# A change to a kernel

A Trainium2 kernel in raw Bass. Each change is traced through the code before it is run; then its result is given, and at the end why.

## The inputs

From the reference program:

~~~python
D_MODEL = 1024
BATCH = 1
SEQ = 256
DEPTH = 2
GRID_W = 64
CTX_LEN = 256
HEAD_DIM = 64
ATTN_SCALE = HEAD_DIM ** -0.5
BLOCK = 128
N_MIX_HEADS = D_MODEL // HEAD_DIM
A_HEADS = N_MIX_HEADS // 2
A_KV_HEADS = A_HEADS // 4
A_WINDOW = 128
B_HEADS = N_MIX_HEADS - A_HEADS
NA_KH_MAX = 8
NA_KW = 16
NA_QCOLS = 16
NA_KCOLS = 32
C_HEADS = D_MODEL // (2 * HEAD_DIM)
C_VDIM = 2 * HEAD_DIM
ROPE_THETA = 10000.0
ROPE_AXIS_DIM = HEAD_DIM // 2
FF_DIM = 256 * math.ceil(8 * D_MODEL / (3 * 256))
N_EXPERTS = 8
TOP_K = 2
EXPERT_FF = 7 * D_MODEL // 2
LN_EPS = 1e-5
N_EVEN = (DEPTH + 1) // 2
N_ODD = DEPTH // 2
DN_ALPHA = (2 * DEPTH) ** 0.25
DN_BETA = (8 * DEPTH) ** -0.25
MASK_VALUE = -1e30
A_Q = A_HEADS * HEAD_DIM
A_KV = A_KV_HEADS * HEAD_DIM
B_W = B_HEADS * HEAD_DIM
AB_SPLITS = [A_Q, A_Q + A_KV, A_Q + 2 * A_KV, A_Q + 2 * A_KV + B_W, A_Q + 2 * A_KV + 2 * B_W]
AB_IN = A_Q + 2 * A_KV + 3 * B_W
AB_OUT = A_Q + B_W
C_QK = C_HEADS * 2 * HEAD_DIM
~~~

The reference program's inputs, by name, type and shape:

~~~text
x: float32 [1, 256, 1024]
c: float32 [1, 1024]
ctx: float32 [1, 256, 1024]
c_ctx: float32 [1024]
w_mod: float32 [2, 1024, 6144]
b_mod: float32 [2, 6144]
ln_g: float32 [2, 2, 1024]
ln_b: float32 [2, 2, 1024]
w_in_ab: float32 [1, 1024, 2304]
w_out_ab: float32 [1, 1024, 1024]
sink_a: float32 [1, 8]
rpb_b: float32 [1, 8, 15, 31]
w_in_c: float32 [1, 1024, 3072]
w_out_c: float32 [1, 1024, 1024]
lam_c: float32 [1, 4, 64]
subln_c: float32 [1, 128]
w_ffn_up: float32 [1, 1024, 5632]
w_ffn_down: float32 [1, 2816, 1024]
w_router: float32 [1, 1024, 8]
w_exp_up: float32 [1, 8, 1024, 7168]
w_exp_down: float32 [1, 8, 3584, 1024]
~~~

## The kernel

This version passes the check below. Parts that the changes do not touch are left out, as marked.

~~~python
import math
from contextlib import ExitStack
import numpy as np
import concourse.bass as bass
from concourse import mybir
F32 = mybir.dt.float32
F32R = mybir.dt.float32r
U32 = mybir.dt.uint32
I32 = mybir.dt.int32
ALU = mybir.AluOpType
ACT = mybir.ActivationFunctionType
AX = mybir.AxisListType
P = 128
D = 1024
KT = D // P
# ... lines 16 to 54 left out
NS = 3
BIG = 2 * P
SLOTS = BIG + NS * LANE
# ... lines 58 to 63 left out
M_FIRST = M_SLOT + NS * NI
# ... lines 65 to 96 left out
def item_constants():
# ... lines 98 to 114 left out
    cm[:, M_3N:M_3N + NE] = NS * n[:NE]
# ... lines 116 to 118 left out
    for j in range(NS):
        cm[:, M_SLOT + j * NI:M_SLOT + (j + 1) * NI] = NS * n + j
    return cm
def trunk(nc, x, ctx_in, vecs, consts, item_consts, w_mod, ln_g, ln_b, w_in_ab, w_out_ab, sink_a, rpb, w_in_c,
          w_out_c, lam_c, subln, w_up, w_down, w_router, w_eup, w_edown, out):
    ctx = ExitStack()
    with ctx:
# ... lines 126 to 161 left out
        S = sb("S", [P, 2, 4, 512], F32, R0 + 58 * K)
# ... lines 163 to 174 left out
        GATE = sb("GATE", [P, 2, D], F32, R0 + 64 * K)
# ... lines 176 to 179 left out
        NST = EFT // 4
        up_order = [(0, 0), (0, 1), ("big", 0), (0, 2), (0, 3), (1, 0), ("big", 1), (1, 1),
                    (1, 2), (1, 3), ("big", 2), (2, 0), (2, 1), (2, 2), ("big", 3), (2, 3)]
        UPI = NS * NST
# ... lines 184 to 209 left out
        FS = sb("FS", [P, KT, NS * LANE], F32, 0)
# ... lines 211 to 224 left out
        YG = sb("YG", [P, 4, 512], F32, 0)
# ... lines 226 to 229 left out
        GS = sb("GS", [P, NS, EFT, LANE], F32, R0 + 40 * K)
        o = R0 + 40 * K + 4 * NS * EFT * LANE
# ... lines 232 to 234 left out
        SSIL = sb("SSIL", [P, NS, P], F32, o); o += 4 * NS * P
# ... lines 236 to 244 left out
        YS = sb("YS", [P, NS, 512], F32, o)
        YSH = sb("YSH", [P, NS, 512], F32R, o); o += 6144
# ... lines 247 to 277 left out
        CHOICE = SR[0:NC, 320:320 + (NS + 1) * NI]
# ... lines 279 to 281 left out
        PS = ctx.enter_context(nc.psum_tensor("PS", [P, 8, 512], F32))
# ... lines 283 to 315 left out
        for st in range(FT // 2):
# ... lines 317 to 461 left out
        s_gev = sem("gathered_modulated")
# ... lines 463 to 484 left out
        s_yg = sem("expert_out_gated")
        s_back01 = sem("back_made_zero_or_one")
        s_yh = sem("gated_out_hi_ready")
        s_ylo = sem("weighted_out_lo_ready")
# ... lines 489 to 625 left out
        def unit_at(st, j, i):
            if isinstance(i, int) and st < 2:
                return ((0, 0), (1, 0), (0, 1), (0, 2), (1, 1), (1, 2)).index((st, j))
            return NS * st + j
        def sum_bank(n):
            return 5 - n % 2
        def small_used(who, what, st, h, i):
            if isinstance(i, int):
                return s_sused, i * SPI + (SPI + small_at1.index(order1.index((who, what, st, h))) + 1)
            return s_sused, i * SPI + (SPI + small_at.index(order.index((who, what, st, h))) + 1)
# ... lines 636 to 756 left out
        def _(pe):
# ... lines 758 to 765 left out
            def mod_columns(u):
                pe.wait_ge(s_modrow, u + 1)
                bank, at = column_place(u)
                for h in range(2):
                    last = nc.tensor.transpose(PS[:, bank, at + h * P:at + (h + 1) * P], mod_row(u)[:, h, :], ident)
                last.then_inc(s_modcol, 1)
            def mod_chunk(m):
                u, q = divmod(m, MQ)
                bank, at = mod_place(u)
# ... lines 775 to 778 left out
                for k in range(2):
                    for j in range(4):
                        last = mm(PS[j * LANE:(j + 1) * LANE, bank, at:at + 256], ST[:, 2 * q + k, :], w[:, k, j, :],
# ... lines 782 to 839 left out
            def h_halves():
                for n, b in enumerate(ln_blocks(0)):
# ... lines 842 to 847 left out
                    for dt in range(KT):
                        bank, at = half_place(1, turn, dt)
                        last = nc.tensor.transpose(PS[:, bank, at + j * P:at + (j + 1) * P],
# ... lines 851 to 853 left out
            def turn_latents(n):
# ... lines 855 to 859 left out
                for dt in range(KT):
                    bank, at = half_place(2, 0, dt)
                    last = nc.tensor.transpose(PS[:, bank, at + n * P:at + (n + 1) * P],
# ... lines 863 to 865 left out
            def turn_context(part):
# ... lines 867 to 871 left out
                for dt in range(4 * part, 4 * part + 4):
                    bank, at = half_place(2, 1, dt)
                    for j in range(2):
                        last = nc.tensor.transpose(PS[:, bank, at + j * P:at + (j + 1) * P],
# ... lines 876 to 1178 left out
            def router():
# ... lines 1180 to 1210 left out
                mm(PS[0:1, 4, 0:NI], CM[0:NC, M_E:M_E + 1], CHOICE[:, NS * NI:], start=True, stop=True).then_inc(s_bte, 1)
# ... lines 1212 to 1214 left out
                n = (NS + 1) * NI
                mm(PS[0:1, 3, 32:32 + n], CM[0:NC, M_C:M_C + 1], CHOICE, start=True, stop=True)
                mm(PS[0:1, 3, 72:72 + NS * NI], CM[0:NC, M_E:M_E + 1], CHOICE[:, 0:NS * NI], start=True,
                   stop=True).then_inc(s_tb, 1)
            def gather_small(dt):
                for b in range(2):
                    last = mm(PS[:, 7 if dt < 4 else 6, dt % 4 * NS * LANE:(dt % 4 + 1) * NS * LANE],
                              X[:, 2 + b, dt * P:(dt + 1) * P], SEL[:, b, BIG:SLOTS], start=(b == 0), stop=(b == 1))
                if dt % 4 == 3:
                    last.then_inc(s_gsm, 1)
            def gather_big(dt):
                for b in range(2):
                    last = mm(PS[:, dt // 2, dt % 2 * BIG:(dt % 2 + 1) * BIG], X[:, 2 + b, dt * P:(dt + 1) * P],
                              SEL[:, b, 0:BIG], start=(b == 0), stop=(b == 1))
                if dt % 2 == 1:
                    last.then_inc(s_gat, 2)
            def gather(i, dt):
                if dt >= 2:
                    pe.wait_ge(s_gev, i * KT + (dt - 1))
                for b in range(2):
                    last = mm(PS[:, 7 if dt % 2 == 0 else 1, 0:SLOTS], X[:, 2 + b, dt * P:(dt + 1) * P],
                              SEL[:, b, 0:SLOTS], start=(b == 0), stop=(b == 1))
                last.then_inc(s_gat, 1)
            def scatter_split(bank, b, n, start, last_half=False):
                hi = YAH[:, n, :] if n < 2 else YSH[:, n - 2, :]
                lo = YLB[:, n, :] if last_half else YLO[:, n, :] if n < 4 else YLX[:, :]
                at = BACKR[:, n, b * P:(b + 1) * P]
                mm(PS[:, bank, :], at, hi, start=start, stop=False)
                return mm(PS[:, bank, :], at, lo, start=False, stop=(n == 1 + NS))
            def scatter_half(b, bank, last_half):
                for n in range(2 + NS):
                    last = scatter_split(bank, b, n, n == 0, last_half)
                last.then_inc(s_sc2, 1)
            def scatter_last(sources):
                for bank, b in ((7, 0), (1, 1)):
                    for n in sources:
                        if n == 1 + NS:
                            mm(PS[:, bank, :], BACKR[:, n, b * P:(b + 1) * P].bitcast(F32), YS[:, n - 2, :], start=False,
# ... lines 1253 to 1259 stand in the diff
                pe.wait_ge(s_ln, ln_before[3])
                pe.wait_ge(s_gate, 12)
                for dt in range(KT):
                    gather_small(dt)
                def phases(i):
                    first = isinstance(i, int)
                    def big_up(st, kq):
# ... lines 1267 to 1272 stand in the diff
                        for g in range(2):
                            if kq == 0 and st >= 1:
                                pe.wait_ge(s_bmul if g else s_bsil, i * (2 * NST) + 2 * st)
                            if kq == 0 and st == 0 and g:
                                if first:
                                    pe.wait_ge(s_gev, KT)
                                    pe.wait_ge(s_fev, KT // 2)
                                else:
                                    pe.wait_ge(s_ylo, i * 10 - 1)
                            for k in range(2):
                                kt = kq * 2 + k
                                for s in range(2):
                                    sl = slice(s * P, (s + 1) * P)
                                    last = mm3(PS[:, 2 * g + s, :], HE[:, kt, sl], LE[:, kt, sl],
                                               wh[:, k, g, :], wl[:, k, g, :], kt == 0, kt == KT - 1)
                        last.then_inc(s_bused, 1)
                    def small_up(st, j, kq):
                        n = unit_at(st, j, i)
                        q = (order1 if first else order).index((j, "u", st, kq))
                        if kq == 0:
                            if n >= 2:
                                pe.wait_ge(s_sev, i * UPI + (n - 1))
                            elif not first:
                                pe.wait_ge(s_ylo, i * 10 - 3)
                        if n == 0:
                            if first:
                                pe.wait_ge(s_gfs, kq // 2 + 1)
                            else:
                                pe.wait_ge(s_gev, i * KT + (2 * kq + 2))
                        pe.wait_ge(*expert_landed(q, i))
                        w = expert_raw(q).rearrange("p (k a n) -> p k a n", k=2, a=4)
                        for k in range(2):
                            kt = 2 * kq + k
                            for a in range(4):
                                last = mm(PS[a * LANE:(a + 1) * LANE, sum_bank(n), 0:256],
                                          FS[:, kt, j * LANE:(j + 1) * LANE], w[:, k, a, :],
# ... lines 1309 to 1318 left out
                    def big_turn(st, s):
# ... lines 1320 to 1325 left out
                        elif not first:
# ... lines 1327 to 1342 left out
                    def big_down(nh, st):
                        n = nh * NST + st
                        a = 4 * NST + n
                        pe.wait_ge(s_tl, i * (2 * NST) + (n + 1))
                        if n == 0:
                            pe.wait_ge(s_bsil, i * (2 * NST) + 2 * NST)
                        pe.wait_ge(s_blo, i * BPI + (BPI + a + 1))
                        wh, wl = kview("m", BH[:, a % 2, :]), kview("m", expert_low(big_place(a, i)))
                        for k in range(4):
                            for s in range(2):
                                sl = slice(s * P, (s + 1) * P)
                                last = mm3(PS[:, 2 * nh + s, :], TH[:, n % 2, k, sl], TL[:, n % 2, k, sl],
                                           wh[:, k, :], wl[:, k, :], st == 0 and k == 0, st == NST - 1 and k == 3)
                        last.then_inc(s_bused, 1)
                    def small_down(nh, st, j, more):
                        q = order.index((j, "d", st, nh))
                        if nh == 0:
                            pe.wait_ge(s_smul, i * UPI + (NS * st + j + 1))
                            if st == 0 and j < 2:
                                pe.wait_ge(s_sev, i * UPI + (UPI - 1 + j))
                            if st == 0 and j == 2:
                                pe.wait_ge(s_bga, i * (2 * NST) + 2 * NST - 1)
                        elif st == 0:
                            pe.wait_ge(s_ylo, i * 10 + (1, 2, 5)[j])
                        pe.wait_ge(*expert_landed(q, i))
                        w = kview("m", expert_raw(q))
                        for k in range(4):
                            last = mm(PS[k * LANE:(k + 1) * LANE, 4 + j, :], GS[:, j, st * 4 + k, :], w[:, k, :],
                                      start=(st == 0), stop=(st == NST - 1))
                        last.then_inc(s_sused, 1)
                    def up_head():
                        for kq in range(4):
                            small_up(0, 0, kq)
                        pe.wait_ge(s_selb, 1)
                        for dt in range(4):
                            gather_big(dt)
                        small_up(1, 0, 0)
# ... lines 1380 to 1389 stand in the diff
                        small_up(0, 1, 1)
                        big_up(0, 2)
                        small_up(0, 1, 2)
                        small_up(0, 1, 3)
                        small_up(0, 2, 0)
                        small_turn(2)
                        big_up(0, 3)
                        small_up(0, 2, 1)
                        small_up(0, 2, 2)
                        big_up(1, 0)
                        small_up(0, 2, 3)
                        big_turn(0, 0)
                        small_up(1, 1, 0)
                        small_turn(3)
                        big_turn(0, 1)
                        big_up(1, 1)
                        small_up(1, 1, 1)
                        back_turn(0)
                        small_up(1, 1, 2)
                        small_up(1, 1, 3)
                        big_up(1, 2)
                        small_up(1, 2, 0)
                        small_turn(4)
                        back_turn(1)
                        small_up(1, 2, 1)
                        big_up(1, 3)
                        small_up(1, 2, 2)
                        small_up(1, 2, 3)
                    def up():
                        if first:
                            up_head()
                        for st in range(2 if first else 0, NST):
                            n = NS * st
                            small_up(st, 0, 0)
                            small_up(st, 0, 1)
                            if st >= 1:
                                small_turn(n - 1)
                            big_up(st, 0)
                            small_up(st, 0, 2)
                            if st == 0 and not first:
                                pe.wait_ge(s_ylo, i * 10)
# ... lines 1431 to 1438 left out
                            big_up(st, 1)
                            small_up(st, 1, 1)
                            if st == 0 and not first:
# ... lines 1442 to 1449 left out
                            big_up(st, 2)
# ... lines 1451 to 1456 left out
                            big_up(st, 3)
                            small_up(st, 2, 3)
                    def down(more):
                        for st in range(NST):
                            small_down(0, st, 0, more)
                            small_down(0, st, 1, more)
                            if st == 0:
                                small_turn(UPI - 1)
                            big_down(0, st)
                            if st == 0:
                                big_turn(NST - 1, 0)
                                big_turn(NST - 1, 1)
                            small_down(0, st, 2, more)
                        for st in range(NST):
                            small_down(1, st, 0, more)
                            small_down(1, st, 1, more)
                            big_down(1, st)
                            if st < WITH2:
                                small_down(1, st, 2, more)
                            if st == 1:
                                pe.wait_ge(s_back01, i + 1)
                                pe.wait_ge(s_ylo, i * 10 + 5)
                                scatter_half(0, 7, False)
                            if st == 2:
                                scatter_half(1, 0, False)
                            if more and st in GATHERS:
                                if st == min(GATHERS):
                                    pe.wait_ge(s_sel, i + 2)
                                    pe.wait_ge(s_selb, i + 2)
                                    pe.wait_ge(s_myd, i * 4 + 2)
                                for dt in GATHERS[st]:
                                    gather(i + 1, dt)
                        for st in range(WITH2, NST):
                            small_down(1, st, 2, more)
                            if more:
                                for dt in TRAILING[st]:
# ... lines 1493 to 1504 stand in the diff
                last_i = last_load(pe)
                phases(0)[0]()
                with pe.Fori(0, last_i) as i:
                    phases(i)[1](True)
                    phases(i + 1)[0]()
                phases(last_i)[1](False)
            project(0)
            attention0()
            project_out(0)
            h_halves()
            ffn()
            project(1)
            attention1()
            project_out(1)
            h_router()
            router()
            experts()
        @block.scalar
        def _(act):
            fn = nc.scalar.activation
            done = [0]
            def split(upto):
                for c in range(done[0], min(upto, C_MOE)):
                    act.wait_ge(*landed("weight", c))
                    if c >= 2:
                        act.wait_ge(*used[c - 2])
                    fn(WH[:, c % 2, 0:width(c)], raw("weight", c)[:, 0:width(c)], ACT.Copy).then_inc(s_hi, 1)
                    done[0] = c + 1
            act.wait_ge(s_vtc, 1)
            for s in range(2):
                fn(ST[:, :, s], VT[:, 96 + 8 * s:104 + 8 * s], ACT.Silu).then_inc(s_silu, 1)
            def mod_row_out(u):
                bank, at = mod_place(u)
                act.wait_ge(s_modused, MQ * u + MQ)
                fn(mod_row(u), PS[:, bank, at:at + 256].rearrange("p (h q) -> p h q", h=2), ACT.Copy)\
                    .then_inc(s_modrow, 1)
# ... lines 1541 to 1699 left out
            def modulate(h, turn, dts):
                l, seg = h // 2, 3 * (h % 2)
                half, toks = half_tokens(h, turn)
                for dt in dts:
                    act.wait_ge(s_hps, h_before[h] + turn * KT + min(dt // 2 * 2 + 2, KT))
                    bank, at = half_place(h, turn, dt)
                    fn(F[:, dt, toks], PS[:, bank, at:at + CTX], ACT.Identity,
# ... lines 1707 to 1773 left out
                if i + 2 < len(units):
                    product_hi(i + 2)
                if i in (2, 4):
                    mod_row_out(MOD_PRE + MOD_ATT + i // 2 - 1)
                if i == DU + 3:
                    mod_row_out(MOD_LAST)
            root_table()
            norm_latents()
            mixer(1)
            h_router()
            act.wait_ge(s_lp, 1)
            fn(LSUM[:, :], PS[:, 4, 0:SEQ], ACT.Copy).then_inc(s_ll, 1)
            act.wait_ge(s_gx, 1)
            fn(EXD, DIF, ACT.Exp).then_inc(s_ge, 1)
            gates(3)
            act.wait_ge(*used[C_MOE - 1])
            def gathered(i, dt):
                act.wait_ge(s_gat, i * KT + (dt + 1))
                ps = PS[:, 7 if dt % 2 == 0 else 1, 0:SLOTS]
                shift, scale = MODC[:, 1, 24 + dt, 0:1], MODC[:, 1, 32 + dt, 0:1]
                fn(FE[:, dt, :], ps[:, 0:BIG], ACT.Identity, bias=shift, scale=scale)
                fn(FS[:, dt, :], ps[:, BIG:SLOTS], ACT.Identity, bias=shift, scale=scale).then_inc(s_gev, 1)
            def gathered_hi(i, kh):
                if not isinstance(i, int):
                    act.wait_ge(s_bused, i * BPI + (kh - 1))
                act.wait_ge(s_gev, i * KT + 4 * (kh + 1))
                half = slice(4 * kh, 4 * kh + 4)
                fn(HE[:, half, :], FE[:, half, :], ACT.Copy).then_inc(s_heh, 1)
            def out_hi(j, nh, i):
                if nh == 0:
                    act.wait_ge(s_back01, i + 1)
                if j == "big":
                    act.wait_ge(s_bused, i * BPI + (4 * NST + (nh + 1) * NST))
                    for s in range(2):
                        fn(YAH[:, s, :], PS[:, 2 * nh + s, :], ACT.Identity, bias=SM[:, 373:374],
                           scale=SLOTW(s)).then_inc(s_y, 1)
                else:
# ... lines 1811 to 1817 stand in the diff
            for dt in range(KT):
                act.wait_ge(s_gsm, dt // 4 + 1)
                last = fn(FS[:, dt, :], PS[:, 7 if dt < 4 else 6, dt % 4 * NS * LANE:(dt % 4 + 1) * NS * LANE],
                          ACT.Identity, bias=MODC[:, 1, 24 + dt, 0:1], scale=MODC[:, 1, 32 + dt, 0:1])
                if dt % 4 == 3:
                    last.then_inc(s_gfs, 1)
            act.wait_ge(*expert_landed(big_at1[0], 0))
            fn(BH[:, 0, :], expert_raw(big_at1[0]), ACT.Copy).then_inc(s_bhi, 1)
            for kh in range(2):
                for dt in (4 * kh, 4 * kh + 1):
                    act.wait_ge(s_gat, 4 * kh + 2)
                    fn(FE[:, dt, :], PS[:, dt // 2, dt % 2 * BIG:(dt % 2 + 1) * BIG], ACT.Identity,
                       bias=MODC[:, 1, 24 + dt, 0:1], scale=MODC[:, 1, 32 + dt, 0:1]).then_inc(s_gev, 2)
                act.wait_ge(s_fev, 2 * kh + 2)
                gathered_hi(0, kh)
            last_i = last_load(act)
            def phases(i):
                def big_hi(a):
                    act.wait_ge(*expert_landed(big_place(a, i), i))
                    if a >= 2 or not isinstance(i, int):
                        act.wait_ge(s_bused, i * BPI + (a - 1))
                    fn(BH[:, a % 2, :], expert_raw(big_place(a, i)), ACT.Copy).then_inc(s_bhi, 1)
                def big_silu(st):
                    act.wait_ge(s_bused, i * BPI + (4 * st + 4))
                    if st >= 1:
                        act.wait_ge(s_bmul, i * (2 * NST) + 2 * st)
                    for s in range(2):
                        fn(MT[:, s, :], PS[:, s, :], ACT.Silu).then_inc(s_bsil, 1)
                def big_copy(st, s):
                    act.wait_ge(s_btp, i * (2 * NST) + (2 * st + s + 1))
                    fn(GA[:, 4 * st:4 * st + 4, s * P:(s + 1) * P],
                       PS[:, big_turn_bank(st, s), :].rearrange("p (k q) -> p k q", k=4), ACT.Copy).then_inc(s_bga, 1)
                def big_product_hi(n):
                    st = n % NST
                    act.wait_ge(s_bused, i * BPI + (4 * NST + max(n - 1, 0)))
                    if n < NST:
                        act.wait_ge(s_bga, i * (2 * NST) + (2 * st + 2))
                    fn(TH[:, n % 2, :, :], GA[:, 4 * st:4 * st + 4, :], ACT.Copy).then_inc(s_th, 1)
                def small_copy(st, j):
                    n = unit_at(st, j, i)
                    act.wait_ge(*small_used(j, "u", st, 3, i))
# ... lines 1859 to 1906 left out
                        small_copy(st, 0)
                        if st >= 1:
                            big_copy(st - 1, 1)
                        big_hi(4 * st + 2)
                        small_silu(st, 0)
                        big_hi(4 * st + 3)
                        if st == 1:
                            back_copy(0)
                        if st == 2:
                            back_copy(2)
                        small_copy(st, 1)
                        big_hi(4 * st + 4)
                        small_silu(st, 1)
                        if st == 1:
                            back_copy(1)
                        big_silu(st)
                        small_copy(st, 2)
                    big_product_hi(0)
                def down(more):
                    for nh in range(2):
                        for st in range(NST):
                            n = nh * NST + st
                            if (nh, st) == (1, 0):
                                for j in (0, 1, "big", 2):
                                    out_hi(j, 0, i)
                            if n + 1 < 2 * NST:
                                big_hi(4 * NST + n + 1)
                            if n == 0:
                                small_silu(NST - 1, 2)
                                big_copy(NST - 1, 0)
                                big_copy(NST - 1, 1)
                            if n + 1 < 2 * NST:
                                big_product_hi(n + 1)
                            if more and nh == 1 and st in GATHERS and st < NST - 1:
                                if st == min(GATHERS):
                                    act.wait_ge(s_sc2, i * 4 + 2)
# ... lines 1943 to 1949 stand in the diff
                    out_hi(0, 1, i)
                    out_hi(1, 1, i)
# ... lines 1952 to 1961 stand in the diff
            phases(0)[0]()
            with act.Fori(0, last_i) as i:
                phases(i)[1](True)
                phases(i + 1)[0]()
            phases(last_i)[1](False)
            for n in range(2):
                act.wait_ge(s_var, 11 + n)
                fn(SQ[:, n:n + 1], SV[:, n:n + 1], ACT.Sqrt).then_inc(s_std, 1)
        @block.vector
        def _(dve):
            v = nc.vector
            done = [0]
            chain = [0]
            term = [0]
            chain_sem = [s_dve]
            def link(ins):
                ins.then_inc(chain_sem[0], 1)
                chain[0] += 1
                dve.wait_ge(chain_sem[0], term[0] + chain[0])
            def split(upto):
                for c in range(done[0], min(upto, C_MOE)):
                    dve.wait_ge(s_hi, c + 1)
                    n = width(c)
                    v.tensor_tensor(WL[:, c % 2, 0:n], raw("weight", c)[:, 0:n], WH[:, c % 2, 0:n].bitcast(F32),
                                    ALU.subtract).then_inc(s_lo, 1)
                    done[0] = c + 1
            dve.wait_ge(s_vt, 1)
            v.tensor_copy(VT[:, :], PS[:, 7, 0:160]).then_inc(s_vtc, 1)
            dve.wait_ge(s_vtc, 1)
            for l in range(DEPTH):
                for seg in (1, 4):
                    at = VT[:, l * 48 + seg * 8:l * 48 + seg * 8 + 8]
                    link(v.tensor_scalar(at, at, 1.0, None, ALU.add))
            def mod_columns(u):
                dve.wait_ge(s_modcol, u + 1)
                bank, at = column_place(u)
                ps = PS[:, bank, at:at + 256].rearrange("p (h j q) -> p h j q", h=2, j=4)[:, :, :, 0:2]
# ... lines 1999 to 2222 left out
            def residual_block(p, nh, b, between=None):
# ... lines 2224 to 2231 left out
                gate = GATE3[:, half] if p == 3 else GATE[:, b // 2, half]
                tmp = TMP3 if p == 3 else TMP
                link(v.tensor_tensor(tmp[:, :], y, gate, ALU.mult))
# ... lines 2235 to 2396 left out
            v.tensor_scalar(CHOICE[:, NS * NI:], CM[0:NC, M_NI:M_NI + NI], RANK, CM[0:NC, M_T0:M_T0 + 1],
# ... lines 2398 to 2410 left out
            v.tensor_copy(TAB[:, TE + NS * NI:TE + (NS + 1) * NI], PS[0:1, 4, 0:NI]).then_inc(s_tabb, 1)
# ... lines 2412 to 2416 left out
            v.tensor_scalar(CHOICE[:, 0:NS * NI], CM[0:NC, M_SLOT:M_SLOT + NS * NI], IDXC, PRES,
# ... lines 2418 to 2420 left out
            n = (NS + 1) * NI
            v.tensor_scalar(TAB[:, TC:TC + n], PS[0:1, 3, 32:32 + n], float(NC), None, ALU.add)
            v.tensor_copy(TAB[:, TE:TE + NS * NI], PS[0:1, 3, 72:72 + NS * NI]).then_inc(s_tab, 1)
# ... lines 2424 to 2426 left out
            def select(i, ready=None):
# ... lines 2428 to 2430 left out
                for b in range(2):
                    for j in range(NS):
# ... lines 2433 to 2440 left out
            def select_weighted(i):
                c, e = slot_loads(i, TC, NC), slot_loads(i, TE, NE - 1)
                dve.wait_ge(s_gat, i * KT + KT)
                for b in range(2):
                    v.tensor_scalar(SEL[:, b, 0:BIG], CM[:, M_IOTA:M_IOTA + BIG], POS[:, b, bass.ds(c[3], 1)],
                                    GW[:, b, bass.ds(e[3], 1)], ALU.is_equal, ALU.mult)
                    for j in range(NS):
                        last = v.tensor_scalar(SEL[:, b, BIG + j * P:BIG + (j + 1) * P], CM[:, M_I32:M_I32 + P],
                                               POS[:, b, bass.ds(c[j], 1)], GW[:, b, bass.ds(e[j], 1)],
                                               ALU.is_equal, ALU.mult)
                last.then_inc(s_selg, 1)
            def gathered_lo(i, kh):
                dve.wait_ge(s_heh, i * 2 + (kh + 1))
                half = slice(4 * kh, 4 * kh + 4)
                v.tensor_tensor(LE[:, half, :], FE[:, half, :], HE[:, half, :].bitcast(F32),
                                ALU.subtract).then_inc(s_he, 1)
            def add_back(part, bank, count):
                dve.wait_ge(s_sc2, count)
                v.tensor_tensor(ACC[part][:, :], ACC[part][:, :], PS[:, bank, :], ALU.add).then_inc(s_myd, 1)
            def blend(n, nh):
                b, half = 2 + n, slice(nh * 512, (nh + 1) * 512)
                if (n, nh) == (0, 0):
                    dve.wait_ge(s_myd, last_i * 4 + 4 - 2)
                    dve.wait_ge(s_gate, 12)
                link(v.tensor_tensor(TMP3[:, :], ACC[2 * n + nh][:, :], GATE3[:, half], ALU.mult))
                link(v.scalar_tensor_tensor(X[:, b, half], X[:, b, half], ALPHA, TMP3[:, :], ALU.mult, ALU.add))
                if nh == 0:
                    link(v.bn_stats(ST6[:, n, 0:6], X[:, b, half]))
            def back_weights(i):
                dve.wait_ge(s_gtc, i * 3 + 3)
                link(v.memset(SM[:, 373:374], 0.0))
                link(v.reduce_sum(SM[:, 368:373], BACK[:, :, :], AX.X))
                v.tensor_scalar(BACKR[:, :, :], BACK[:, :, :], 0.0, None, ALU.not_equal).then_inc(s_back01, 1)
            def half_lo(n, nh, i):
                dve.wait_ge(s_y, i * 10 + (10 + 5 * nh + (3, 4, 1, 2, 5)[n]))
                ps = PS[:, n, :] if nh == 0 and n < 2 else PS[:, 2 + n, :]
                hi = YAH[:, n, :] if n < 2 else YSH[:, n - 2, :]
# ... lines 2478 to 2498 stand in the diff
                for n in range(2):
                    half = X[:, 2 + n, 512:1024]
                    dve.wait_ge(s_sc2, i * 4 + 3 + n)
                    link(v.tensor_tensor(half, half, PS[:, (7, 1)[n], :], ALU.add))
                    link(v.bn_stats(ST6[:, n, 6:12], half))
                    link(v.bn_aggr(MV[:, n, :], ST6[:, n, :]))
                    v.tensor_scalar(SV[:, n:n + 1], MV[:, n, 1:2], EPS, None, ALU.add).then_inc(s_var, 1)
                dve.wait_ge(s_lnr3, 32)
                for n in range(2):
                    xb = X[:, 2 + n, :]
                    link(v.scalar_tensor_tensor(xb, xb, MV[:, n, 0:1], LNR3[:, 0, :], ALU.subtract, ALU.mult))
                    dve.wait_ge(s_std, 11 + n)
                    link(v.reciprocal(RS[:, n:n + 1], SQ[:, n:n + 1]))
                    for h in range(2):
                        cols = slice(h * 512, (h + 1) * 512)
                        v.scalar_tensor_tensor(X[:, 2 + n, cols], X[:, 2 + n, cols], RS[:, n:n + 1], LNR3[:, 1, cols],
                                               ALU.mult, ALU.add).then_inc(s_fin, 1)
            dve.wait_ge(s_gpx, 1)
            v.tensor_tensor(X[:, 3, :], X[:, 3, :], LNR[:, 1, :], ALU.add).then_inc(s_ln, 1)
            dve.wait_ge(s_tab, 1)
            select(0)
            dve.wait_ge(s_ge, 1)
            link(v.tensor_scalar(SUD, EXD, 1.0, None, ALU.add))
            link(v.reciprocal(WTOP[:, :, 0], SUD))
            link(v.tensor_tensor(WTOP[:, :, 1], EXD, WTOP[:, :, 0], ALU.mult))
            link(v.tensor_tensor(OHW, OH, WTOP.unsqueeze(3).to_broadcast([P, 2, 2, NE]), ALU.mult))
            link(v.tensor_tensor(GW, OHW[:, :, 0, :], OHW[:, :, 1, :], ALU.add))
            def gathered_odd(kh):
                for dt in (4 * kh + 2, 4 * kh + 3):
                    dve.wait_ge(s_gat, 4 * kh + 4)
                    v.tensor_scalar(FE[:, dt, :], PS[:, dt // 2, dt % 2 * BIG:(dt % 2 + 1) * BIG],
                                    MODC[:, 1, 32 + dt, 0:1], MODC[:, 1, 24 + dt, 0:1], ALU.mult, ALU.add)\
                        .then_inc(s_fev, 1)
            gathered_odd(0)
            dve.wait_ge(s_bhi, 1)
            v.tensor_tensor(expert_low(big_at1[0]), expert_raw(big_at1[0]), BH[:, 0, :].bitcast(F32), ALU.subtract)\
# ... lines 2535 to 2540 left out
            def phases(i):
                first = isinstance(i, int)
# ... lines 2543 to 2581 left out
                def up():
                    if first:
                        up_head()
                    for st in range(2 if first else 0, NST):
# ... lines 2586 to 2588 left out
                        if st == 0 and not first:
                            add_back(1, 6, i * 4 - 1)
                        big_lo(4 * st + 2)
                        small_product(st, 0)
                        if st == 0 and not first:
                            add_back(3, 6, i * 4)
                        big_lo(4 * st + 3)
                        if st == 0:
                            select_weighted(i)
                        big_lo(4 * st + 4)
                        small_product(st, 1)
                        if st == NST - 1:
                            big_product_lo(0)
                        big_product(st)
                    small_product(NST - 1, 2)
                def down(more):
                    for nh in range(2):
                        for st in range(NST):
                            n = nh * NST + st
                            if (nh, st) == (1, 0):
                                for slot in (2, 3, 0, 1, 4):
                                    half_lo(slot, 0, i)
                            if n + 1 < 2 * NST:
                                big_lo(4 * NST + n + 1)
                                big_product_lo(n + 1)
                            if (nh, st) == (0, 1):
                                back_weights(i)
                            if (nh, st) == (1, 1):
                                add_back(0, 7, i * 4 + 1)
                            if (nh, st) == (1, 2):
                                add_back(2, 0, i * 4 + 2)
                                if more:
                                    select(i + 1, i * 3 + 3)
                            if not more and nh == 1 and 3 <= st:
                                blend(*((0, 0), (1, 0), (0, 1), (1, 1))[st - 3])
                    if not more:
                        last_sums(i)
                        return
                    if more:
# ... lines 2628 to 2636 stand in the diff
            phases(0)[0]()
            with dve.Fori(0, last_i) as i:
                phases(i)[1](True)
                phases(i + 1)[0]()
            chain_sem[0], chain[0], term[0] = s_dve2, 0, 0
            phases(last_i)[1](False)
INPUTS = ["x", "ctx", "vecs", "consts", "item_consts", "w_mod", "ln_g", "ln_b", "w_in_ab", "w_out_ab", "sink_a", "rpb_b",
          "w_in_c", "w_out_c", "lam_c", "subln_c", "w_ffn_up", "w_ffn_down", "w_router", "w_exp_up", "w_exp_down"]
def in_chunks(w, axes):
    w = w.transpose(axes)
    return np.ascontiguousarray(w).reshape(*w.shape[:-2], CW)
def mod_chunks(w):
    w = w.reshape(DEPTH, MQ, 2, P, 6, 2, 4, P)
    first = w[0, :, :, :, 0:2].swapaxes(3, 4)
    units = np.concatenate([first, w[0, :, :, :, 2:6], w[1]], axis=3)
    return np.ascontiguousarray(units.transpose(3, 0, 2, 1, 5, 4, 6)).reshape(MOD_UNITS, MQ, P, CW)
def kernel(**inputs):
    import concourse.bacc as bacc
    from concourse.bass_utils import run_bass_kernel_spmd
    given = {k: np.ascontiguousarray(v) for k, v in inputs.items()}
    given["vecs"] = np.concatenate([given["b_mod"].reshape(-1, P), given["c"].reshape(-1, P),
                                    given["c_ctx"].reshape(-1, P)]
                                   + [given[n][l, j].reshape(-1, P) for l, j in ((0, 0), (0, 1), (1, 0))
                                      for n in ("ln_g", "ln_b")], axis=0)
    given["w_mod"] = mod_chunks(given["w_mod"])
    w = given["w_exp_up"].reshape(NE, 4, 2, P, 2, EFF // 512, 512).transpose((0, 5, 1, 3, 2, 4, 6))
    given["w_exp_up"] = np.ascontiguousarray(w).reshape(NE, EFF // 512, 4, P, CW)
    given["w_exp_down"] = in_chunks(given["w_exp_down"].reshape(NE, EFF // 512, 4, P, 2, 512), (0, 4, 1, 3, 2, 5))
    given["consts"] = shape_constants()
    given["item_consts"] = item_constants()
    nc = bacc.Bacc("TRN2", target_bir_lowering=False, num_devices=1)
    arrays, args = {}, []
    for name in INPUTS:
        a = given[name]
        arrays["in_" + name] = a
        args.append(nc.dram_tensor("in_" + name, a.shape, mybir.dt.from_np(a.dtype), kind="ExternalInput").ap())
    args.append(nc.dram_tensor("out_0", (1, SEQ, D), F32, kind="ExternalOutput").ap())
    trunk(nc, *args)
    return run_bass_kernel_spmd(nc, [arrays], core_ids=[0]).results[0]["out_0"]
~~~

## The check

Each version is built for the chip and then run in the instruction-level simulator with its race detector on. The run must end, and the outputs must be finite and agree with the reference within bounds. A version can fail by a data race, a semaphore race, a deadlock, NaN or inf, wrong values, a read of memory that it has not written, or a refusal by the build. The simulator fills memory that was never written with NaN and refuses most reads of bytes that still belong to an earlier tile.

## Change 1, to the kernel above

~~~diff
--- before.py
+++ after.py
@@ -1253,7 +1253,7 @@
                                stop=True)\
                                 .then_inc(s_sc2, 1)
                         else:
-                            scatter_split(bank, b, n, n == 0)
+                            scatter_split(bank, b, n, n == 2)
             def experts():
                 pe.wait_ge(s_tab, 1)
                 pe.wait_ge(s_sel, 1)
@@ -1267,6 +1267,8 @@
                         a = 4 * st + kq
                         if st == 0 and kq % 2 == 0:
                             pe.wait_ge(s_he, i * 2 + (kq // 2 + 1))
+                        if a == 0 and not first:
+                            pe.wait_ge(s_gev, i * KT + KT)
                         pe.wait_ge(s_blo, i * BPI + (BPI + a + 1))
                         wh = BH[:, a % 2, :].rearrange("p (k g n) -> p k g n", k=2, g=2)
                         wl = expert_low(big_place(a, i)).rearrange("p (k g n) -> p k g n", k=2, g=2)
@@ -1380,10 +1382,10 @@
                         for dt in range(4, KT):
                             gather_big(dt)
                         small_up(1, 0, 1)
-                        big_up(0, 0)
                         small_up(1, 0, 2)
                         small_turn(0)
                         small_up(1, 0, 3)
+                        big_up(0, 0)
                         big_up(0, 1)
                         small_up(0, 1, 0)
                         small_turn(1)
@@ -1493,12 +1495,13 @@
                                     gather(i + 1, dt)
                             if not more and st == NST - 2:
                                 pe.wait_ge(s_myd, i * 4 + 1)
-                                pe.wait_ge(s_ylo, i * 10 + 7)
-                                scatter_last((0, 1))
-                            if not more and st == NST - 1:
-                                pe.wait_ge(s_ylo, i * 10 + 9)
-                                scatter_last((2, 3))
+                                pe.wait_ge(s_ylo, i * 10 + 6)
+                                scatter_last((2,))
                         if not more:
+                            pe.wait_ge(s_ylo, i * 10 + 8)
+                            scatter_last((0, 1))
+                            pe.wait_ge(s_ylo, i * 10 + 9)
+                            scatter_last((3,))
                             pe.wait_ge(s_ylo, i * 10 + 10)
                             scatter_last((4,))
                     return up, down
@@ -1811,7 +1814,7 @@
                     act.wait_ge(*small_used(j, "d", NST - 1, nh, i))
                     fn(YSH[:, j, :], PS[:, 4 + j, :], ACT.Identity, bias=SM[:, 373:374], scale=SLOTW(2 + j)).then_inc(s_y, 1)
             def out_last_hi(n):
-                act.wait_ge(s_yg, n + 1)
+                act.wait_ge(s_yg, (2, 3, 1, 4)[n])
                 hi = YAH[:, n, :] if n < 2 else YSH[:, n - 2, :]
                 fn(hi, YG[:, n, :], ACT.Identity, bias=SM[:, 373:374], scale=SLOTW(n)).then_inc(s_yh, 1)
             act.wait_ge(s_tab, 1)
@@ -1943,7 +1946,7 @@
                                 for dt in GATHERS[st]:
                                     gathered(i + 1, dt)
                     if not more:
-                        for n in range(4):
+                        for n in (2, 0, 1, 3):
                             out_last_hi(n)
                         fn(SM[:, 247:248], SM[:, 246:247], ACT.Sqrt)
                         return
@@ -1952,10 +1955,10 @@
                     for dt in GATHERS[NST - 1]:
                         gathered(i + 1, dt)
                     gathered_hi(i + 1, 0)
+                    phases(i + 1)[2](0)
                     for dt in TRAILING[4] + TRAILING[5]:
                         gathered(i + 1, dt)
                     out_hi("big", 1, i)
-                    phases(i + 1)[2](0)
                     gathered_hi(i + 1, 1)
                     out_hi(2, 1, i)
                 return up, down, big_hi
@@ -2478,21 +2481,23 @@
                 lo = YLB[:, n, :] if nh == 1 else YLO[:, n, :] if n < 4 else YLX[:, :]
                 v.scalar_tensor_tensor(lo, ps, SLOTW(n), hi.bitcast(F32), ALU.mult, ALU.subtract).then_inc(s_ylo, 1)
             def last_lo(n):
-                dve.wait_ge(s_yh, n + 1)
+                dve.wait_ge(s_yh, (2, 3, 1, 4)[n])
                 hi = YAH[:, n, :] if n < 2 else YSH[:, n - 2, :]
                 v.scalar_tensor_tensor(YLO[:, n, :], YG[:, n, :], SLOTW(n), hi.bitcast(F32), ALU.mult, ALU.subtract)\
                     .then_inc(s_ylo, 1)
             def last_sums(i):
                 gate = GATE3[:, 512:1024]
+                def small_last(j):
+                    dve.wait_ge(*small_used(j, "d", NST - 1, 1, i))
+                    v.tensor_tensor(YG[:, 2 + j, :], PS[:, 4 + j, :], gate, ALU.mult).then_inc(s_yg, 1)
+                small_last(0)
+                last_lo(2)
                 dve.wait_ge(s_bused, i * BPI + BPI)
                 for s in range(2):
                     v.tensor_tensor(YG[:, s, :], PS[:, 2 + s, :], gate, ALU.mult).then_inc(s_yg, 1)
-                for s in range(2):
-                    last_lo(s)
-                for j in range(NS - 1):
-                    dve.wait_ge(*small_used(j, "d", NST - 1, 1, i))
-                    v.tensor_tensor(YG[:, 2 + j, :], PS[:, 4 + j, :], gate, ALU.mult).then_inc(s_yg, 1)
-                    last_lo(2 + j)
+                small_last(1)
+                for n in (0, 1, 3):
+                    last_lo(n)
                 dve.wait_ge(*small_used(NS - 1, "d", NST - 1, 1, i))
                 v.scalar_tensor_tensor(YS[:, NS - 1, :], PS[:, 3 + NS, :], SLOTW(1 + NS), gate, ALU.mult, ALU.mult)\
                     .then_inc(s_ylo, 1)
@@ -2628,9 +2633,9 @@
                         for slot in (2, 3):
                             half_lo(slot, 1, i)
                         gathered_lo(i + 1, 0)
+                        phases(i + 1)[2](0)
                         for slot in (0, 1):
                             half_lo(slot, 1, i)
-                        phases(i + 1)[2](0)
                         gathered_lo(i + 1, 1)
                         half_lo(4, 1, i)
                 return up, down, big_lo
~~~

### Trace

1. Hunks in order.
 - `scatter_split` in `scatter_last`: start flag moves from `n == 0` to `n == 2`, banks 7 and 1.
 - `big_up`: new wait `s_gev, i * KT + KT` at a = 0 when not first.
 - `up_head`: `big_up(0, 0)` moves behind `small_up(1,0,2)`, `small_turn(0)`, `small_up(1,0,3)`.
 - PE `down(False)`: sources go (2), (0,1), (3), (4), with `s_ylo` at +6, +8, +9, +10.
 - ACT `out_last_hi`: `s_yg` index (2,3,1,4)[n], called for n = 2, 0, 1, 3.
 - ACT `down(True)`: `phases(i+1)[2](0)`, which is `big_hi(0)`, moves before the trailing `gathered` calls and `out_hi("big",1)`.
 - DVE `last_lo` and `last_sums`: `s_yh` index and order change. YG[2] is written before the `s_bused` wait.
 - DVE `down(True)`: `big_lo(0)` moves before `half_lo(0,1)` and `half_lo(1,1)`.

2. Accumulation flags. Calls now run n = 2, 0, 1, 3, 4 on each of banks 7 and 1. In `scatter_split` the hi matmul takes `start=(n == 2)`, so it is true only on the first call, and the lo matmul has `start=False`. The Trainium skill's PSUM page says that the first matmul of a group clears the bits of its bank over the written quadrants and that later ones without the flag add. The first call has the flag and no later one does. Between them PE runs `small_down(1, 6, 2)` on bank 4+2 = 6, which leaves the bits of banks 7 and 1 alone. The stop and the `s_sc2` increment stay with n = 4. Sound.

3. Are banks 7 and 1 free at the first `scatter_last`? Bank 7 was read by `add_back(0, 7, ...)`, which gives `s_myd` i*4+1, and PE still waits for that value. Bank 1 held `big_down(0, ...)` for s = 1. It was read by `out_hi("big", 0)` and by `half_lo(1, 0)`, one of the first five `s_ylo` increments. The wait for i*10+6 covers it.

4. Does the wait for +6 at st = NST-2 block its own producer? EFF = 3584 gives EFT = 28 and NST = 7. `last_lo(2)` needs `out_last_hi(2)`, which needs `small_last(0)`, which waits for the `s_sused` of `small_down(1, 6, 0)`. If the scatter stood in the nh = 1 loop before the last one, PE at st = 5 would never reach it. The indentation of `if not more and st == NST - 2` matches `if more:` under `for st in range(WITH2, NST)`. That is the last loop, and the nh = 1 loop before it has already issued slots 0, 1 and big through st = 6. No cycle there.

5. Counts in the last item.
 - DVE `s_yg`: `small_last(0)` gives 1 (YG[2]), the two big products give 2 and 3 (YG[0], YG[1]), `small_last(1)` gives 4 (YG[3]). ACT waits for 1, 2, 3, 4 at n = 2, 0, 1, 3 through (2,3,1,4).
 - ACT `s_yh`: 1, 2, 3, 4 in that same order, and `last_lo` uses the same table.
 - `s_ylo`: last_lo(2) is +6, 0 is +7, 1 is +8, 3 is +9, the final YS is +10. PE waits for +6 for (2), +8 for (0,1), +9 for (3), +10 for (4).
 Each wait matches its data.

6. Cycle between DVE and ACT in `last_sums`? DVE blocks in `last_lo(2)` on `s_yh` 1. ACT needs only `s_yg` 1, already given. The wait for `s_bused` i*BPI+BPI is met by `big_down(1, 6)`, issued before PE's first `scatter_last`. `small_last(1)` needs `small_down(1, 6, 1)`, also issued before. No cycle.

7. `small_last(0)` reads bank 4 while PE may run `small_down(1,6,1)` on bank 5, `big_down(1,6)` on banks 2 and 3, and slot 2 on bank 6. No bank is shared. Overwriting YSH[0] and YLO[2]: their PE readers were `scatter_half` at st = 1 and 2, before `small_down(1,6,0)`. The TensorE page says matmuls complete in program order, so the `s_sused` count covers those reads, and ACT inherits it through `s_yg`.

8. Is YG[2] free before `big_down(1, 6)` ends? YG is `[P, 4, 512]` F32 at 0, so YG[2] is bytes 4096 to 6143. FS, also at 0, takes 8*96*4 = 3072 bytes and ends below it. FS and HE/LE are last read in `up`, before this PE instruction. TH, TL, BH or the low copy used by `big_down(1, 6)` could conflict if placed there. Their declarations are left out, so this stays a residual risk without a printed fault.

9. New `big_up` wait. For item i+1, `big_up(0,0)` with g = 0 writes banks 0 and 1, and bank 1 is also the odd-dt bank of `gather`. ACT reads dt = 7 in `gathered`. `big_hi(0)` formerly followed all gathered reads, so `s_blo` implied them; now it does not. `s_gev >= i*KT + KT` is exactly all eight, since each `gathered` adds 1 and the first item adds 4*2 = 8. The access is ordered. Bank 0's last reader, `add_back(2, 0, ...)`, is earlier on DVE than `big_lo(0)`.

10. `big_hi(0)` of item i+1 moved earlier. It writes BH[0] after `s_bused >= (i+1)*BPI - 1`, which is all but `big_down(1, 6)`. That last one has a = 41, odd, and reads BH[1]; the last BH[0] reader is a = 40. Covered without `out_hi("big", 1)`. For `big_lo(0)`, the old order also implied `big_down(1, 6)` complete. The first call writes `expert_low(big_at1[0])` from `expert_raw(big_at1[0])`, indexed by landing place; whether the low copy shares the raw slot is in a left-out line. If it does, landing covers it.

11. Deadlock through the weight ring? ACT now waits for landing of big chunk 0 of item i+1 before evacuating the trailing gathers, and PE's `gather` needs `s_gev >= dt-1`. PE has issued `big_down(1,6)` before the last loop. `up_order` puts big 0 third, so its load sits only a few places beyond the last `small_down` chunks. Only a very shallow ring would make it wait for `small_down(1,6,2)`. The ring depth and loader lines are left out; nothing printed closes a cycle. `gathered_hi(i+1,0)` needs four gathers and stayed in front, unchanged.

12. `s_y` order on ACT is still 0, 1, big, 2, and on DVE `s_ylo` order is still 2, 3, 0, 1, 4. PE's `i*10-3`, `-1` and `i*10` keep their meaning. `half_lo(0,1)` behind `big_lo(0)` delays +8 and +9, needed only by `big_up(0,0)` at g = 1. `big_lo(0)` needs nothing from that matmul.

13. `up_head`. At i = 0, `big_up(0,0)` still waits `s_he` 1 (dt 0 to 3 evacuated, banks 0 and 1), then `s_gev` 8 and `s_fev` 4 for banks 2 and 3. The sequence among small chunks and among big chunks is unchanged, so both used counts hold. Could `small_turn(0)` now wait for an ACT copy that is behind `big_hi(2)`, which needs `s_bused` 1? The head of ACT is left out. The steady loop prints `small_copy(st, 0)` before `big_hi(4 * st + 2)`, and `big_hi(1)` has no used wait, so the same order there would be free of a cycle.

14. Weighing. No printed line gives a fault. The riskiest printed access, `big_up(0,0)` overwriting bank 1 after the earlier `big_hi(0)`, is closed by the new `pe.wait_ge(s_gev, i * KT + KT)`. The residual risks are YG[2]'s unseen neighbours, the ACT head order and the ring depth. The forecast is a pass.

Verdict before the run: it passes the check (chance of passing: 80 in 100).

### Result

The version passed the check. It also gave the right result on a Trainium2 chip.

## Why change 1 passed

A near version failed with a data race:

~~~text
PsumBankConflict: PSUM bank conflict (core 0): PE WRITE(PS) and the earlier Activation READ(PS) both use PSUM bank 1, partitions 0-31, and nothing orders them: the earlier instruction is Activation instruction #638 and engine PE is only synchronized with Activation instructions through #634.
Prior Instruction I-14784 : ACT Activation out=[dt.float32@FS_93_set+672:[[768, 128], [1, 96]]] in=[dt.float32@PS_set+768:[[4096, 128], [1, 96]], dt.float32@MODC_60_set+158:[[192, 128], [1, 1]], dt.float32@MODC_60_set+174:[[192, 128], [1, 1]], 0] func=ActivationFunctionType.Identity  update:S[gathered_modulated]++1
[cut]
~~~

From that version to this one:

~~~diff
--- before.py
+++ after.py
@@ -1268,4 +1268,6 @@
                         if st == 0 and kq % 2 == 0:
                             pe.wait_ge(s_he, i * 2 + (kq // 2 + 1))
+                        if a == 0 and not first:
+                            pe.wait_ge(s_gev, i * KT + KT)
                         pe.wait_ge(s_blo, i * BPI + (BPI + a + 1))
                         wh = BH[:, a % 2, :].rearrange("p (k g n) -> p k g n", k=2, g=2)
~~~

The easiest place to break is PSUM bank 1 at the start of the next item. `gather` puts odd `dt` there, ACT reads it in `gathered`, and `big_up(0, 0)` overwrites it with `PS[:, 2 * g + s, :]` at g = 0, s = 1. Before the change, `phases(i + 1)[2](0)` stood behind every `gathered` call on ACT, so PE's `s_blo` wait, which depends on that `big_hi(0)`, covered all eight reads. The change moves `big_hi(0)` ahead of the trailing ones, so `s_blo` no longer covers them.

The new `pe.wait_ge(s_gev, i * KT + KT)` demands all eight increments. The near version lacks only that wait and its `if a == 0 and not first:`. Its message shows PE writing bank 1 against Activation #638, which reads PS at element 768 (bank 1, column 256) and writes FS at 672 = 7 * 96. That is `gathered` for dt = 7, with PE synchronized only through #634. The message does not name the PE instruction; it is likely `big_up(0, 0)`, and #634 is likely the moved `big_hi(0)`, followed by two reads each for dt 6 and 7.

The deciding rule, that both engines' accesses to a bank must be ordered, comes from the message. The PSUM page agrees: two engines accessing one bank and quadrant at the same time raise an error on the chip, so such accesses must be guarded with semaphores. The near version on a chip: not run.

The trace in hindsight. The forecast was right, and step 9 decided it: it found that `s_blo` had lost its cover of the dt = 7 read and that the new `s_gev` wait restores it, which the near version's message bears out. One wording is false. Step 12 says +8 and +9 are "needed only by `big_up(0,0)` at g = 1"; the later `pe.wait_ge(s_ylo, i * 10)` cannot be met without them either. It comes after that matmul on PE, so nothing changes. The counts recompute: BPI is 42, `big_down(1, 6)` has a = 41, FS takes 3072 bytes. Steps 8, 10, 11 and 13 rested partly on left-out lines (YG's neighbours, the low copy's slot, ring depth, ACT's head). The passing run settles those doubts for this version, and the chip gave the right result.

To carry over. When an instruction whose semaphore another engine waits on is moved earlier in its queue, list the reads it used to follow and check that the waiting engine gets its own wait for them before it overwrites their PSUM bank.
